# A change to a kernel

A Trainium2 kernel in raw Bass. Each change is traced through the code before it is run; then its result is given, and at the end why.

## The inputs

From the reference program:

~~~python
D_MODEL = 1024
BATCH = 1
SEQ = 256
DEPTH = 2
HEAD_DIM = 64
MLA_HEADS = 6
MLA_NOPE = 64
MLA_ROPE = 32
MLA_V = 64
MLA_Q_RANK = 256
MLA_KV_RANK = 128
ROPE_THETA = 10000.0
MLA_Q_BLOCK = 128
MOBA_HEADS = 6
MOBA_BLOCK = 256
MOBA_TOPK = 3
MOBA_Q_CHUNK = 32
DIL_PATTERNS = ((128, 1), (512, 4), (2048, 16))
DIL_GROUP_HEADS = 4
DIL_HEADS = DIL_GROUP_HEADS * len(DIL_PATTERNS)
N_ALIBI = DIL_HEADS + MOBA_HEADS
N_BRANCHES = 3
D_FF = 2816
NORM_EPS = 1e-6
NEG_INF = -1e30
MLA_IN = MLA_Q_RANK + MLA_KV_RANK + MLA_ROPE
MOBA_IN = 3 * MOBA_HEADS * HEAD_DIM
DIL_IN = 3 * DIL_HEADS * HEAD_DIM
GATE_IN = N_BRANCHES * D_MODEL
IN_COLS = MLA_IN + MOBA_IN + DIL_IN + GATE_IN
MLA_OUT = MLA_HEADS * MLA_V
MOBA_OUT = MOBA_HEADS * HEAD_DIM
DIL_OUT = DIL_GROUP_HEADS * HEAD_DIM
CHUNK = 64
Q_BLOCK = 128
LN_EPS = 1e-5
DEEPNORM_ALPHA = (2 * DEPTH) ** 0.25
DEEPNORM_BETA = (8 * DEPTH) ** -0.25
FFN_RES = 0.5
H_A = 8
HD_A = 64
ROT_A = HD_A // 4
ROPE_THETA_2 = 500000.0
H_B = 16
def setup_inputs(seed=0):
    out = dict(first_inputs(seed))
    for name, value in second_inputs(seed + 1).items():
        if name != "x":
            out[name + "_2"] = value
    return out
def setup_inputs(seed=0):
    import zlib
    import numpy as np
    out = dict(_drawn_inputs(seed))
    spreads = {}
    factors = {'ffn1_norm': 8.0,
     'mix_norm': 8.0,
     'q_norm': 8.0,
     'kv_norm': 8.0,
     'ffn2_norm': 8.0,
     'final_norm': 19.848,
     'gate_bias_2': 8.0,
     'diff_lambda_2': 6.29,
     'diff_subln_g_2': 33.563,
     'ssm_conv_b_2': 8.0,
     'ssm_A_log_2': 28.864,
     'ssm_D_2': 29.92,
     'ssm_norm_g_2': 26.24}
    for name, (base, spread) in spreads.items():
        noise = np.random.default_rng([zlib.crc32(name.encode()), seed]).standard_normal(out[name].shape)
        drawn = base * np.exp(spread * noise) if base else spread * noise
        out[name] = jnp.asarray(drawn.astype(out[name].dtype))
    for name, factor in factors.items():
        out[name] = (out[name] * factor).astype(out[name].dtype)
    return out
~~~

## The kernel

This version passes the check below. Parts that the changes do not touch are left out, as marked.

~~~python
import math
from collections import deque
from contextlib import ExitStack
import numpy as np
import concourse.bass as bass
from concourse import mybir
F32 = mybir.dt.float32
F32R = mybir.dt.float32r
ACT = mybir.ActivationFunctionType
ALU = mybir.AluOpType
AX_X = mybir.AxisListType.X
D = 1024
DFF = 2816
NCH = DFF // 256
NEG = -1e30
PIECE = 1024
BLOCK = 2048
NRAW = 3
NHL = 5
SKEW = 4
N_IN1 = 6944
MIX2 = 11792
QA, KA, VA, ZB, XBC, DTB, QC, KC, VC, GP = (0, 1024, 2048, 3072, 4096, 5632, 5648, 6672, 7696, 8720)
ALPHA = 4.0 ** 0.25
SLOPES = [2.0 ** (-8.0 * i / 18) for i in range(1, 19)]
def plan():
    pieces = []
    def gemm(key, idx, nk, ranges):
        width = sum(c1 - c0 for _, c0, c1 in ranges)
        per = PIECE // width
        for k in range(0, nk, per):
            pieces.append((key, width, [(idx, kt, ranges) for kt in range(k, min(nk, k + per))]))
    def ffn(key, l, gate, up, shift, down):
        for c in range(NCH):
            gemm((key, "up", l, c), (l,), 8,
                 [(gate, 256 * c, 256 * c + 256), (up, shift + 256 * c, shift + 256 * c + 256)])
        gemm((key, "down", l), (l,), 22, [(down, 0, 1024)])
# ... lines 38 to 68 left out
        for key, at in (("qa", QA), ("ka", KA), ("va", VA), ("qc", QC), ("kc", KC), ("vc", VC)):
# ... lines 70 to 81 left out
_Q = [("w_in", 416 + 128 * i) for i in range(6)] + [("w_in", 1568 + 128 * i) for i in range(12)]
QK1 = [[(n, c, c + 128) for n, c in _Q[4 * i:4 * i + 4]] for i in range(5)]
COLS = {}
def cols_plan():
    out, at = [], 0
    for l in (0, 1):
        for name, n in (("ffn1_norm", 8), ("mix_norm", 8), ("q_norm", 2), ("kv_norm", 1), ("ffn2_norm", 8),
                        ("diff_subln_g_2", 1), ("ssm_norm_g_2", 8), ("ssm_conv_w_2", 48), ("ssm_conv_b_2", 12),
                        ("ssm_dt_bias_2", 1), ("ssm_A_log_2", 1)):
            out.append((name, l, at, n))
            COLS[(name, l)] = at
            at += n
    return out, at
_COLS, NCOLS = cols_plan()
VROWS = ["final"] + [(l, n) for l in (0, 1) for n in
                     ("ln1_g", "ln1_b", "gb0", "gb1", "gb2", "ln2_g", "ln2_b", "ln3_g", "ln3_b")]
def place_pieces():
    blocks, cur, used = [], [], 0
    for i, (key, width, kts) in enumerate(plan()):
        n = width * len(kts)
        if used + n > BLOCK:
            blocks.append((cur, used))
            cur, used = [], 0
        cur.append((i, used, n))
        used += n
    blocks.append((cur, used))
    return blocks
class Engine:
    def __init__(self, sem):
        self.sem, self.queue, self.n, self.met = sem, [], 0, {}
    def need(self, *tokens):
        for t in tokens:
            if t is None:
                continue
            if isinstance(t, (list, deque)):
                self.need(*t)
                continue
            sem, v = t
            if self.met.get(id(sem), 0) < v:
                self.met[id(sem)] = v
                self.queue.append(lambda e, sem=sem, v=v: e.wait_ge(sem, v))
    def go(self, fn):
        self.n += 1
        self.queue.append(lambda e, fn=fn: fn(e).then_inc(self.sem, 1))
        return (self.sem, self.n)
    def put(self, fn):
        self.queue.append(fn)
    def run(self, e):
        for fn in self.queue:
            fn(e)
class Pool:
    def __init__(self, bufs):
        self.free = deque((b, []) for b in bufs)
    def get(self):
        return self.free.popleft()
    def put(self, buf, tokens):
        self.free.append((buf, list(tokens)))
class Line:
    def __init__(self, sem, buf):
        self.sem, self.buf, self.n, self.free = sem, buf, 0, []
def bass_two_blocks(nc: bass.Bass, x, wpack, cols, rows, vrows, ident_d, bias_d, msk_d, rope_d, scratch, out):
    ctx = ExitStack()
    with ctx:
        counter = [0]
        def sbuf(shape, dt=F32, scope=ctx):
            counter[0] += 1
            return scope.enter_context(nc.sbuf_tensor(f"t{counter[0]}", shape, dt))
        def sem(name):
            return ctx.enter_context(nc.semaphore(name))
        pe, act, dve, pool = (Engine(sem(n)) for n in ("s_pe", "s_act", "s_dve", "s_pool"))
        sp = Engine(sem("s_sp"))
        psum = [ctx.enter_context(nc.psum_tensor(f"ps{i}", [128, 512], F32)) for i in range(8)]
        mmb, aux = Pool(psum[0:4]), Pool(psum[4:8])
        RAW = [sbuf([128, BLOCK]) for _ in range(NRAW)]
        HI = [sbuf([128, PIECE], F32R) for _ in range(NHL)]
        LO = [sbuf([128, PIECE], F32R) for _ in range(NHL)]
        X = [sbuf([128, D])[:, :] for _ in range(2)]
        XNB = sbuf([128, 2, D])
        XN = [XNB[:, t, :] for t in (0, 1)]
        ident = sbuf([128, 128])
        colt = sbuf([128, NCOLS])
        STAT = sbuf([128, 512])
        stat_at = [0]
        def stat(n):
            if stat_at[0] + n > 512:
                stat_at[0] = 0
            a = STAT[:, stat_at[0]:stat_at[0] + n]
            stat_at[0] += n
            return a
        class XT:
            def __init__(self, nk, scope=ctx):
                self.H = sbuf([128, nk, 256], F32R, scope)
                self.L = sbuf([128, nk, 256], F32R, scope)
                self.tok = [[None, None] for _ in range(nk)]
                self.free = []
        xT = XT(8)
        phalf = sbuf([128, 2])
        t_half = pool.go(lambda e: e.memset(phalf[:, :], -0.5))
        def A(out, in_, func, need=(), scale=1.0, bias=None, accum=None):
            act.need(*need)
            kw = {}
            if bias is not None:
                kw["bias"] = bias
            if accum is not None:
                kw["accum_out"] = accum
            return act.go(lambda e: e.activation(out, in_, func, scale=scale, **kw))
        def TT(out, a, b, op, need=(), eng=None):
            g = eng or dve
            g.need(*need)
            return g.go(lambda e: e.tensor_tensor(out, a, b, op))
        def TS(out, a, s1, s2, op0, op1=None, need=()):
            dve.need(*need)
            if op1 is None:
                return dve.go(lambda e: e.tensor_scalar(out, a, s1, None, op0))
            return dve.go(lambda e: e.tensor_scalar(out, a, s1, s2, op0, op1))
        def STT(out, a, s, b, op0, op1, need=()):
            dve.need(*need)
            return dve.go(lambda e: e.scalar_tensor_tensor(out=out, in0=a, scalar=s, in1=b, op0=op0, op1=op1))
        def RED(out, a, op, need=(), negate=None):
            dve.need(*need)
            return dve.go(lambda e: e.tensor_reduce(out, a, AX_X, op, negate=negate))
        def RCP(out, a, need=()):
            dve.need(*need)
            return dve.go(lambda e: e.reciprocal(out, a))
        def CP(out, a, need=()):
            dve.need(*need)
            return dve.go(lambda e: e.tensor_copy(out, a))
        def mm(out, l, r, start, stop, last=False, skip=False):
            fn = lambda e: e.matmul(out, l, r, start=start, stop=stop, skip_group_check=skip)
            return pe.go(fn) if last else pe.put(fn)
        def tr(out, in_, last=False):
            k = in_.shape[0]
            fn = lambda e: e.transpose(out, in_, ident[0:k, 0:k])
            return pe.go(fn) if last else pe.put(fn)
        def rsqrt(var, need):
            n = var.shape[-1]
            r = stat(n)
            pool.need(t_half, *need)
            return r, pool.go(lambda e: e.tensor_tensor(r, var, phalf[:, 0:n], ALU.pow))
        def bc(ap, n):
            return ap.unsqueeze(2).broadcast_to([ap.shape[0], ap.shape[1], n])
        def bc1(ap, n):
            return ap.unsqueeze(1).broadcast_to([ap.shape[0], n, ap.shape[1]])
        def once(out, in_, name):
            s = sem(name)
            sp.put(lambda e: e.dma_start(out, in_).then_inc(s, 16))
            return (s, 16)
        def load(line, out, in_, need=()):
            sp.need(*line.free, *need)
            line.free = []
            line.n += 1
            sp.put(lambda e: e.dma_start(out, in_).then_inc(line.sem, 16))
            return (line.sem, 16 * line.n)
        pieces = plan()
        blocks = place_pieces()
        dsem = [sem(f"s_w{i}") for i in range(NRAW)]
        where = {}
        offs, at = [], 0
        for b, (ps, used) in enumerate(blocks):
            offs.append(at)
            at += 128 * used
            for i, off, n in ps:
                where[i] = (b, off, n)
        class Stream:
            u = 0
            loaded = 0
            split = [0, 0]
            t_raw = {}
            t_hi = {}
            t_lo = {}
            t_pe = {}
            def load(self):
                b = self.loaded
                if b >= len(blocks):
                    return
                if b >= NRAW:
                    last = blocks[b - NRAW][0][-1][0]
                    if last not in self.t_lo:
                        return
                    sp.need(self.t_hi[last], self.t_lo[last])
                used = blocks[b][1]
                src = wpack[offs[b]:offs[b] + 128 * used].rearrange("(p c) -> p c", p=128)
                dst = RAW[b % NRAW][:, 0:used]
                sp.put(lambda e: e.dma_start(dst, src).then_inc(dsem[b % NRAW], 16))
                self.t_raw[b] = (dsem[b % NRAW], 16 * (b // NRAW + 1))
                self.loaded += 1
            def halve(self, i, part):
                b, off, n = where[i]
                raw = RAW[b % NRAW][:, off:off + n]
                hi, lo = HI[i % NHL][:, 0:n], LO[i % NHL][:, 0:n]
                if part == 0:
                    self.t_hi[i] = A(hi, raw, ACT.Copy, [self.t_raw[b], self.t_pe.get(i - NHL)])
                else:
                    self.t_lo[i] = TT(lo, raw, hi.bitcast(F32), ALU.subtract,
                                      [self.t_raw[b], self.t_hi[i], self.t_pe.get(i - NHL)])
            def ahead(self):
                while self.loaded < len(blocks) and (self.loaded < NRAW or
                                                     blocks[self.loaded - NRAW][0][-1][0] in self.t_lo):
                    self.load()
            def take(self, key, j=0):
                i = self.u + j
                assert pieces[i][0] == key, (pieces[i][0], key)
                self.ahead()
                for part, upto in ((0, self.u + NHL), (1, self.u + NHL - 1)):
                    while self.split[part] < min(len(pieces), upto):
                        self.halve(self.split[part], part)
                        self.split[part] += 1
                        self.ahead()
                assert self.split[1] > i
                _, width, kts = pieces[i]
                return HI[i % NHL], LO[i % NHL], width, [kt for _, kt, _ in kts], [self.t_hi[i], self.t_lo[i]]
            def done(self, tok):
                self.t_pe[self.u] = tok
                self.u += 1
                bg_step()
        S = Stream()
        fibers = deque()
        chain = deque()
        def bg_step():
            while chain:
                try:
                    next(chain[0])
                    break
                except StopIteration:
                    chain.popleft()
            for f in list(fibers):
                try:
                    next(f)
                except StopIteration:
                    fibers.remove(f)
        def bg_drain():
            while fibers or chain:
                bg_step()
        def gemm(key, xt, nk, outs, need=(), mid=None, pre=None, post=None):
            pe.need(*need)
            def rows(piece, t):
                hi, lo, w, kts, ready = piece
                pe.need(*ready)
                sl = slice(128 * t, 128 * t + 128)
                for i, kt in enumerate(kts):
                    pe.need(xt.tok[kt][t])
                    o = i * w
                    for n, (xs, ws) in enumerate(((xt.H, hi), (xt.H, lo), (xt.L, hi))):
                        for ap, c0, c1 in outs[t]:
                            last = n == 2 and i == len(kts) - 1 and c1 == w
                            tok = mm(ap, xs[:, kt, sl], ws[:, o + c0:o + c1], kt == 0 and n == 0,
                                     kt == nk - 1 and n == 2, last)
                return tok
            total = sum(1 for p in pieces[S.u:S.u + 32] if p[0] == key)
            late = min(SKEW, total) if mid else 0
            toks = [None, None]
            for _ in range(total - late):
                piece = S.take(key)
                toks = [rows(piece, t) for t in (0, 1)]
                S.done(toks[1])
            if late:
                for j in range(late):
                    if pre and j == late - 1:
                        pre()
                    toks[0] = rows(S.take(key, j), 0)
                mid(toks[0])
                for j in range(late):
                    if post and j == late - 1:
                        post()
                    toks[1] = rows(S.take(key), 1)
                    S.done(toks[1])
            return toks
        def gemm_w(key, xt, nk, outs, need=()):
            pe.need(*need)
            seen = 0
            while seen < nk:
                hi, lo, w, kts, ready = S.take(key)
                pe.need(*ready)
                for i, kt in enumerate(kts):
                    pe.need(*xt.tok[kt])
                    for m, ap in enumerate(outs):
                        o = i * w + 128 * m
                        for n, (ws, xs) in enumerate(((hi, xt.H), (hi, xt.L), (lo, xt.H))):
                            last = n == 2 and m == len(outs) - 1 and i == len(kts) - 1
                            tok = mm(ap, ws[:, o:o + 128], xs[:, kt, :], kt == 0 and n == 0 and m % 2 == 0,
                                     kt == nk - 1 and n == 2, last, skip=True)
                seen += len(kts)
                S.done(tok)
            return [tok, tok]
        def to_T(src, toks, nk, xt, gain=None, at=0):
            last = None
            for k in range(0, nk, 2):
                m = min(2, nk - k)
                ps, free = aux.get()
                pe.need(*free, *toks)
                for j in range(m):
                    for t in (0, 1):
                        last = tr(ps[:, 256 * j + 128 * t:256 * j + 128 * t + 128],
                                  src[t][:, 128 * (k + j):128 * (k + j) + 128], last=(j == m - 1 and t == 1))
                if gain is None:
                    hi = xt.H[:, at + k:at + k + m, :].rearrange("p a b -> p (a b)")
                    lo = xt.L[:, at + k:at + k + m, :].rearrange("p a b -> p (a b)")
                    t1 = A(hi, ps[:, 0:256 * m], ACT.Copy, [last, xt.free])
                    t2 = TT(lo, ps[:, 0:256 * m], hi.bitcast(F32), ALU.subtract, [last, t1, xt.free])
                else:
                    for j in range(m):
                        t1 = A(xt.H[:, at + k + j, :], ps[:, 256 * j:256 * j + 256], ACT.Copy, [last, xt.free],
                               scale=gain[:, k + j:k + j + 1])
                    for j in range(m):
                        hi, lo = xt.H[:, at + k + j, :], xt.L[:, at + k + j, :]
                        g = gain[:, k + j:k + j + 1]
                        p = ps[:, 256 * j:256 * j + 256]
                        t2 = STT(lo, p, g, hi.bitcast(F32), ALU.mult, ALU.subtract, [last, t1, xt.free])
                for j in range(m):
                    xt.tok[at + k + j] = [[t1, t2], [t1, t2]]
                aux.put(ps, [t1, t2])
            return last
# ... lines 394 to 418 left out
        def col(name, l, n):
            return colt[:, COLS[(name, l)]:COLS[(name, l)] + n]
        state = {"x": [[], []], "xn": [], "rstd": [None, None], "later": [], "second": None, "early": False}
# ... lines 422 to 425 left out
        S.ahead()
        def mean_square(t, halves, eps=1e-6):
            ss, ms = stat(2), stat(1)
            for n in (0, 1):
                a = A(XN[t][:, 512 * n:512 * n + 512], X[t][:, 512 * n:512 * n + 512], ACT.Square,
                      [halves[n], state["xn"]], accum=ss[:, n:n + 1])
            b = TS(ms, ss[:, 0:1], ss[:, 1:2], 1.0 / D, ALU.add, ALU.mult, [a])
            b = TS(ms, ms, eps, None, ALU.add, need=[b])
            return rsqrt(ms, [b])
        VR = [Line(sem(f"s_vr{i}"), None) for i in range(2)]
        vr_at = [0]
        def vrow(name):
            line = VR[vr_at[0] % 2]
            vr_at[0] += 1
            i = VROWS.index(name)
            return line, load(line, line.buf[:, :], vrows[i:i + 1, :].broadcast_to([128, D]))
        def enter_scaled(gain):
            def f(t, halves):
                state["rstd"][t] = mean_square(t, halves)
                state["early"] = True
                def turned():
                    for n in (0, 1):
                        a = turn(X[t], [halves[n], t_id, t_col], t, range(4 * n, 4 * n + 4), xT, gain)
                    state["x"][t] = [*halves, a]
                return turned
            return f
        def enter_rms(gain):
            def f(t, halves):
                r, c = mean_square(t, halves)
                cols_ = [slice(512 * n, 512 * n + 512) for n in (0, 1)]
                a = [TS(XN[t][:, cs], X[t][:, cs], r, None, ALU.mult, need=[c]) for cs in cols_]
                state["rstd"][t] = None
                state["x"][t] = [*halves, *a]
                state["early"] = False
                def turned():
                    for n in (0, 1):
                        b = turn(XN[t], [a[n], t_id, t_col], t, range(4 * n, 4 * n + 4), xT, gain)
                    state["xn"] = [b]
                return turned
            return f
        def turn_x(t, a):
            state["early"] = False
            def turned():
                for n in (0, 1):
                    b = turn(X[t], [a[n], t_id], t, range(4 * n, 4 * n + 4), xT)
                def scale_x():
                    state["x"][t] = [TS(X[t], X[t], ALPHA, None, ALU.mult, need=[*a, b])]
                state["later"].append(scale_x)
            return turned
        def enter_final():
            line, tl = vrow("final")
            def f(t, halves):
                r, c = mean_square(t, halves)
                state["rstd"][t] = None
                a = []
                for n in (0, 1):
                    cs = slice(512 * n, 512 * n + 512)
                    a.append(STT(X[t][:, cs], X[t][:, cs], r, line.buf[:, cs], ALU.mult, ALU.mult, [c, tl]))
                line.free.append(a[1])
                return turn_x(t, a)
            return f
        def enter_ln(g, b):
            (lg, tg), (lb, tb) = vrow(g), vrow(b)
            def f(t, halves):
                st_, mv, ve = stat(12), stat(2), stat(1)
                for n in (0, 1):
# ... lines 492 to 509 left out
        def between(tok=None):
            if state["second"]:
                state["second"]()
            state["second"] = None
        def between_early():
            if state["early"]:
                between()
        def run_later():
            for f in state["later"]:
                f()
            state["later"] = []
        def swiglu(key, l, hT, sring, update):
            def act_half(hb, free, t, bank, tok):
                rs = state["rstd"][t]
                if rs is None:
                    a = A(hb[:, t, :], bank[:, 0:256], ACT.Silu, [tok, *free])
                    th = TT(hb[:, t, :], hb[:, t, :], bank[:, 256:512], ALU.mult, [a, tok])
                else:
                    r, tr_ = rs
                    a = A(hb[:, t, :], bank[:, 0:256], ACT.Silu, [tok, tr_, *free], scale=r)
                    th = STT(hb[:, t, :], bank[:, 256:512], r, hb[:, t, :], ALU.mult, ALU.mult, [a, tok, tr_])
                mmb.put(bank, [th])
                return th
            def turn_later(c, hb, th):
                yield
                ps, free = aux.get()
                pe.need(*free, *th)
                for j in (0, 1):
                    for t in (0, 1):
                        last = tr(ps[:, 256 * j + 128 * t:256 * j + 128 * t + 128],
                                  hb[:, t, 128 * j:128 * j + 128], last=(j == 1 and t == 1))
                hi = hT.H[:, 2 * c:2 * c + 2, :].rearrange("p a b -> p (a b)")
                lo = hT.L[:, 2 * c:2 * c + 2, :].rearrange("p a b -> p (a b)")
                t1 = A(hi, ps[:, :], ACT.Copy, [last])
                t2 = TT(lo, ps[:, :], hi.bitcast(F32), ALU.subtract, [last, t1])
                hT.tok[2 * c] = hT.tok[2 * c + 1] = [[t1, t2], [t1, t2]]
                aux.put(ps, [t1, t2])
                sring.put(hb, [last])
            for c in range(NCH):
                banks, need = two()
                hb, free = sring.get()
                th = []
                def mid(tok):
                    th.append(act_half(hb, free, 0, banks[0], tok))
                    between()
                toks = gemm((key, "up", l, c), xT, 8, [[(b[:, :], 0, 512)] for b in banks], need,
                            mid if c == 0 else None, pre=between_early)
                for t in range(len(th), 2):
                    th.append(act_half(hb, free, t, banks[t], toks[t]))
                f = turn_later(c, hb, th)
                next(f)
                fibers.append(f)
                if c == 1:
                    run_later()
            xT.free = [toks[1]]
            (b01, n01), (b23, n23) = two(), two()
            banks = [b01, b23]
            outs = [[(banks[t][n][:, :], 512 * n, 512 * n + 512) for n in (0, 1)] for t in (0, 1)]
            turned = []
            def post():
                if state["early"]:
                    turned.pop()()
            toks = gemm((key, "down", l), hT, 22, outs, n01 + n23,
                        lambda tok: turned.append(update(0, banks[0], tok)), post=post)
            state["fence"] = [toks[1]]
            if turned:
                turned[0]()
            state["second"] = update(1, banks[1], toks[1])
        def two():
            (a, f), (b, g) = mmb.get(), mmb.get()
            return [a, b], f + g
        def one():
            a, f = mmb.get()
            return [a], f
        def ffn(key, l, then):
            with ExitStack() as ph:
                hT = XT(22, ph)
                sring = Pool([sbuf([128, 2, 256], F32, ph) for _ in range(2)])
                def update(t, banks, tok):
                    halves = []
                    for n in (0, 1):
                        xs = X[t][:, 512 * n:512 * n + 512]
                        halves.append(STT(xs, banks[n][:, :], 0.5, xs, ALU.mult, ALU.add, [tok, *state["x"][t]]))
                        mmb.put(banks[n], [halves[n]])
                    return then(t, halves)
                swiglu(key, l, hT, sring, update)
        def product_out(key, l, then):
            halves = [[], []]
            for n in (0, 1):
                banks, need = two()
                def update(t, tok):
                    xs = X[t][:, 512 * n:512 * n + 512]
                    halves[t].append(TT(xs, xs, banks[t][:, :], ALU.add, [tok, *state["x"][t]]))
                    mmb.put(banks[t], [halves[t][-1]])
                turned = []
                def mid(tok):
                    update(0, tok)
                    turned.append(then(0, halves[0]))
                def post():
                    if state["early"]:
                        turned.pop()()
                toks = gemm((key, l, n), xT, 8, [[(b[:, :], 0, 512)] for b in banks], need, mid if n else None,
                            post=post)
                state["fence"] = [toks[1]]
                if n == 0:
                    update(0, toks[0])
                elif turned:
                    turned[0]()
                update(1, toks[1])
            state["second"] = then(1, halves[1])
        def softmax_scores(S_mm, scale, bias, bias_tok, need, tmp, nm, den, slope=1.0):
            ps, free = aux.get()
            pe.need(*free, *need)
            qT, kT = S_mm
            mm(ps[:, 0:128], qT[:, 0:128], kT[:, 0:128], True, True)
            t0 = mm(ps[:, 128:384], qT[:, 128:256], kT[:, 0:256], True, True, True)
            sm, f2 = tmp.get()
            t1 = STT(sm[:, :], ps[:, 0:384], scale / slope, bias, ALU.mult, ALU.add, [t0, bias_tok, *f2])
            aux.put(ps, [t1])
            RED(nm[:, 0:1], sm[:, 0:128], ALU.max, [t1], negate=True)
# ... lines 630 to 632 left out
            def exps(pr):
                p, f3 = pr.get()
                A(p[:, 0:128], sm[:, 0:128], ACT.Exp, [t2, *f3], scale=slope, bias=nm[:, 0:1], accum=den[:, 0:1])
                t3 = A(p[:, 128:384], sm[:, 128:384], ACT.Exp, scale=slope, bias=nm[:, 1:2], accum=den[:, 1:2])
                tmp.put(sm, [t3])
                return p, t3, den
            return exps, t1
        def turn_probs(p, need, pr, pt):
            ps, free = aux.get()
            pe.need(*free, *need)
            for j in range(3):
                t0 = tr(ps[:, 128 * j:128 * j + 128], p[:, 128 * j:128 * j + 128], last=(j == 2))
            pr.put(p, [t0])
            q, f = pt.get()
            t1 = A(q[:, :], ps[:, 0:384], ACT.Copy, [t0, *f])
            aux.put(ps, [t1])
            return q, t1
        def values(q, t_q, v, dv, pt, need=()):
            ps, free = aux.get()
            pe.need(*free, t_q, *need)
            mm(ps[:, 0:dv], q[:, 0:128], v[0], True, True)
            mm(ps[:, dv:2 * dv], q[:, 128:256], v[0], True, False)
            t0 = mm(ps[:, dv:2 * dv], q[:, 256:384], v[1], False, True, True)
            pt.put(q, [t0])
            return ps, t0
        def mixer1(l, blk, then):
            with ExitStack() as ph:
                QK = sbuf([128, 18, 256], F32, ph)
                V = sbuf([128, 2, 1152], F32, ph)
# ... lines 662 to 664 left out
                Odl = sbuf([128, 2, 256], F32, ph)
                oT = [XT(3, ph) for _ in range(2)]
                tmp = Pool([sbuf([128, 384], F32, ph) for _ in range(2)])
                pr = Pool([sbuf([128, 384], F32, ph) for _ in range(3)])
# ... lines 669 to 672 left out
                fence = state["fence"]
                def finish(o_view, den2, n):
                    def f(ps, t0, need):
                        r = stat(2)
                        a = RCP(r, den2, need)
                        b = TT(o_view, ps[:, 0:2 * n].rearrange("p (t d) -> p t d", t=2), bc(r, n), ALU.mult,
                               [a, t0])
                        aux.put(ps, [b])
                        return b
                    return f
                nmd, dnd = stat(24), stat(24)
                def heads():
                    act.put(lambda e: e.preload_act_table_set("natural_log_exp_and_others"))
                    items = [("mo", h) for h in range(6)] + [("di", h) for h in range(12)]
                    probs, pts = {}, {}
                    for s in range(len(items) + 4):
                        if 0 <= s - 1 < len(items):
                            probs[s - 1] = probs[s - 1](pr)
                        if 0 <= s < len(items):
                            kind, h = items[s]
                            qb, kb = (h // 2, 3 + h // 2) if kind == "mo" else (6 + h // 2, 12 + h // 2)
                            rows_ = slice(64 * (h % 2), 64 * (h % 2) + 64)
                            if kind == "mo":
                                nm, den = stat(2), stat(2)
                            else:
                                nm = nmd.rearrange("p (t h) -> p h t", t=2)[:, h, :]
                                den = dnd.rearrange("p (t h) -> p h t", t=2)[:, h, :]
                            table, slope = (3, SLOPES[12 + h]) if kind == "mo" else (h // 4, SLOPES[h])
                            probs[s], _ = softmax_scores((QK[rows_, qb, :], QK[rows_, kb, :]), 0.125,
                                                         blk["dist"][:, table, :], blk["t_dist"],
# ... lines 703 to 706 left out
                        if 0 <= s - 3 < len(items):
                            kind, h = items[s - 3]
                            q, tq = pts[s - 3]
                            if kind == "mo":
                                v = [V[:, t, 64 * h:64 * h + 64] for t in (0, 1)]
                                nv = [t_v[0, 0], t_v[0, 1]]
                            else:
                                v = [V[:, t, 384 + 64 * h:448 + 64 * h] for t in (0, 1)]
                                nv = [t_v[1 + h // 6, 0], t_v[1 + h // 6, 1]]
                            ps, t0 = values(q, tq, v, 64, pt, nv)
                            if kind == "mo":
                                res["mo"] = finish(Omo[:, :, 64 * h:64 * h + 64], probs[s - 3][2], 64)(
                                    ps, t0, [probs[s - 3][1]])
                            else:
                                t1 = CP(Odn[:, :, 64 * h:64 * h + 64],
                                        ps[:, 0:128].rearrange("p (t d) -> p t d", t=2), [t0])
                                aux.put(ps, [t1])
                                res["dn"] = [t1, probs[s - 3][1]]
                        yield
                        if s % 3 == 2:
                            yield
                    lg, ls = stat(24), stat(24)
                    a = A(lg, dnd, ACT.Ln, res["dn"])
                    b = TT(ls, lg, nmd, ALU.subtract, [a])
                    v4 = lambda ap: ap.rearrange("p (t g h) -> p t g h", t=2, g=3)
                    v4h = lambda ap: ap.rearrange("p (t g h) -> p t h g", t=2, g=3)
                    mx, sm_, e = stat(8), stat(8), stat(24)
                    c = RED(mx.rearrange("p (t h) -> p t h", t=2), v4h(ls), ALU.max, [b])
                    m3 = mx.rearrange("p (t h) -> p t h", t=2)
                    for g in range(3):
                        d = TT(v4(ls)[:, :, g, :], v4(ls)[:, :, g, :], m3, ALU.subtract, [c])
                    a = A(e, ls, ACT.Exp, [d])
                    b = RED(sm_.rearrange("p (t h) -> p t h", t=2), v4h(e), ALU.add, [a])
                    s3 = sm_.rearrange("p (t h) -> p t h", t=2)
                    for g in range(3):
# ... lines 742 to 755 left out
                with ExitStack() as pm:
# ... lines 757 to 765 left out
                    tm = {}
                    def rope(dst, src, t, h, need):
                        cc, ss = blk["rope"][:, t, 0:32], blk["rope"][:, t, 32:64]
                        a3 = ra[:, t, 0:32 * h].rearrange("p (h d) -> p h d", h=h)
                        b3 = rb[:, t, 0:32 * h].rearrange("p (h d) -> p h d", h=h)
                        TT(a3, src, bc1(cc, h), ALU.mult, [*need, blk["t_rope"]])
                        t1 = TT(b3, src, bc1(ss, h), ALU.mult)
                        TT(dst[:, :, 0:16], a3[:, :, 0:16], b3[:, :, 16:32], ALU.subtract, [t1])
                        return TT(dst[:, :, 16:32], a3[:, :, 16:32], b3[:, :, 0:16], ALU.add), t1
# ... lines 775 to 879 left out
                    def v_chunk(j):
                        c0 = 384 * j
                        banks, need = two()
                        tok = gemm(("v1", l, j), xT, 8, [[(b[:, 0:384], 0, 384)] for b in banks], need)
                        for t in (0, 1):
                            dst = V[:, t, c0:c0 + 384]
                            t1 = (A(dst, banks[t][:, 0:384], ACT.Copy, [tok]) if t == 0
                                  else CP(dst, banks[t][:, 0:384], [tok]))
                            t_v[j, t] = t1
                            mmb.put(banks[t], [t1])
                    def all_heads():
                        yield from mla_heads()
                        res["mla_done"] = True
                        to_T([Omla[:, t, :] for t in (0, 1)], [res["mla"]], 3, oT[0])
                        yield from heads()
                        to_T([Odl[:, t, :] for t in (0, 1)], [res["di"]], 2, oT[1])
                    fibers.append(all_heads())
                    for c in (1, 2, 3):
                        qk_chunk(c)
                    v_chunk(0)
                    qk_chunk(4)
                    v_chunk(1)
                    v_chunk(2)
                    assert res["mla_done"]
                G = sbuf([128, 2, 3072], F32, ph)
                gated = set()
                t_g = {}
                for c in range(6):
                    banks, need = two()
                    tok = gemm(("g1", l, c), xT, 8, [[(b[:, :], 0, 512)] for b in banks], need)
                    if not fibers:
                        gated.add(c)
                    for t in (0, 1):
                        t_g[c, t] = A(G[:, t, 512 * c:512 * c + 512], banks[t][:, :],
                                      ACT.Copy if fibers else ACT.Sigmoid, [tok])
                        mmb.put(banks[t], [t_g[c, t]])
                bg_drain()
                order = [(r, nk) for r, _, nk in BR1]
                for r, _ in order:
                    for c in (2 * r, 2 * r + 1):
                        for t in (0, 1):
                            if c not in gated:
                                g = G[:, t, 512 * c:512 * c + 512]
                                t_g[c, t] = A(g, g, ACT.Sigmoid, [t_g[c, t]])
                third = lambda: to_T([Omo[:, t, :] for t in (0, 1)], [res["mo"]], 3, oT[0])
                branches("br1", l, order, [oT[0], oT[1], oT[0]], G, t_g, XN, state["xn"], third)
                product_out("o1", l, then)
        def branches(key, l, order, ots, G, t_g, dst, dfree, third):
            merged = {}
            for i, (r, nk, *_) in enumerate(order):
                for n in (0, 1):
                    banks, need = two()
                    def merge(t, tok):
                        m = dst[t][:, 512 * n:512 * n + 512]
                        g = G[:, t, 1024 * r + 512 * n:1024 * r + 512 * n + 512]
                        if i == 0:
                            a = TT(m, banks[t][:, :], g, ALU.mult, [tok, t_g[2 * r + n, t], dfree])
                            mmb.put(banks[t], [a])
                        else:
                            b = TT(g, banks[t][:, :], g, ALU.mult, [tok, t_g[2 * r + n, t]])
                            mmb.put(banks[t], [b])
                            a = TT(m, m, g, ALU.add, [b, merged[t, n]])
                        merged[t, n] = a
                    late = i == len(order) - 1 and n == 1
                    def mid(tok):
                        merge(0, tok)
                        for t in (0, 1):
                            state["xn"] = [turn(dst[t], [merged[t, 0]], t, range(0, 4), xT)]
                    toks = gemm((key, l, r, n), ots[i], nk, [[(b[:, :], 0, 512)] for b in banks], need,
                                mid if late else None)
                    if not late:
                        merge(0, toks[0])
                    merge(1, toks[1])
                ots[i].free = [toks[1]]
                if i == 0:
                    third()
            for t in (0, 1):
                state["xn"] = [turn(dst[t], [merged[t, 1]], t, range(4, 8), xT)]
        with ExitStack() as b1:
            blk = {}
# ... lines 960 to 978 left out
        def once2(out, in_, name):
            sp.need(*fence_b2)
            return once(out, in_, name)
# ... lines 982 to 994 left out
        def mixer2(l, then):
            lam_init = 0.8 - 0.6 * math.exp(-0.3 * l)
            fence = state["fence"]
            with ExitStack() as ph:
                OA = sbuf([128, 2, 1024], F32, ph)
                OB = sbuf([128, 2, 1024], F32, ph)
                OC = XNB
# ... lines 1002 to 1009 left out
                QKA = R1[:, 0:4096].rearrange("p (a b) -> p a b", a=16)
                VAt = R1[:, 4096:6144].rearrange("p (a b) -> p a b", a=2)
                reg2 = ExitStack()
                Z = XN
                BC = sbuf([128, 4, 256], F32, reg2)
                XD = sbuf([128, 2, 1024], F32, reg2)
                ARS = [sbuf([128, 4, 256], F32, reg2) for _ in range(2)]
                MS = [sbuf([128, 4, 384], F32, reg2) for _ in range(2)]
                CB = sbuf([128, 2, 384], F32, reg2)
                cacc = Pool([sbuf([128, 256], F32, reg2) for _ in range(3)])
                ROT = Pool([sbuf([128, 512], F32, reg2) for _ in range(2)])
# ... lines 1021 to 1045 left out
                def z_post(banks, tok, n):
                    for t in (0, 1):
                        a = A(Z[t][:, 512 * n:512 * n + 512], banks[t][:, :], ACT.Silu, [tok, state["xn"]])
                        mmb.put(banks[t], [a])
                        tk["z", n, t] = a
                    yield
# ... lines 1052 to 1062 left out
                def sums(q):
                    src = scratch[l, 4 * q:4 * q + 4, :].unsqueeze(0).broadcast_to([128, 4, 256])
                    return load(ar_lines[q % 2], ARS[q % 2][:, :, :], src, [tk["scr"]])
                def dts():
# ... lines 1067 to 1082 left out
                    scr_line.n += 1
                    sp.put(lambda e: e.dma_start(scratch[l], arow).then_inc(scr_line.sem, 16))
                    tk["scr"] = (scr_line.sem, 16 * scr_line.n)
                    tk["ar"] = [sums(0), sums(1)]
# ... lines 1087 to 1108 left out
                def conv_tile(ct, src, prev):
                    acc, free = cacc.get()
                    w = colt[:, COLS[("ssm_conv_w_2", l)] + 4 * ct:COLS[("ssm_conv_w_2", l)] + 4 * ct + 4]
                    b = colt[:, COLS[("ssm_conv_b_2", l)] + ct:COLS[("ssm_conv_b_2", l)] + ct + 1]
                    a = A(acc[:, :], src, ACT.Identity, [tk["xbc"], *free, fence, prev], scale=w[:, 3:4], bias=b)
                    for s in (1, 2, 3):
                        a = STT(acc[:, s:256], src[:, 0:256 - s], w[:, 3 - s:4 - s], acc[:, s:256], ALU.mult, ALU.add,
                                [a])
                    return acc, a
                def products_cb():
                    for g in (0, 1):
                        ps, free = aux.get()
                        pe.need(*free, *t_bc)
                        mm(ps[:, 0:256], BC[:, g, 0:128], BC[:, 2 + g, 0:256], True, True)
                        a = mm(ps[:, 256:384], BC[:, g, 128:256], BC[:, 2 + g, 128:256], True, True, True)
                        tk["cb", g] = TT(CB[:, g, :], ps[:, 0:384], tri, ALU.mult, [a, t_tri])
                        aux.put(ps, [tk["cb", g]])
                        yield
# ... lines 1127 to 1157 left out
                def xbc_chunk(c):
                    banks, need = two()
                    outs = [banks[m // 2][:, 256 * (m % 2):256 * (m % 2) + 256] for m in range(4)]
                    tk["xbc"] = gemm_w(("xbc", l, c), xT, 8, outs, need)
                    chain.append(conv_tiles(c, banks, outs))
                for c in (2, 0, 1):
                    xbc_chunk(c)
                def ssd():
# ... lines 1166 to 1168 left out
                    for s in range(4 * 3 + 7):
# ... lines 1170 to 1179 left out
                        M = MS[q % 2]
                        hs = slice(4 * q, 4 * q + 4)
                        if q < 4 and r == 0:
                            AR = ARS[q % 2]
# ... lines 1184 to 1204 left out
                        if r == 0 and 0 <= q < 4:
                            M = MS[q % 2]
# ... lines 1207 to 1233 left out
                def rope_chunk(name, n, base):
                    banks, need = two()
                    tok = gemm((name, l, n), xT, 8, [[(b[:, :], 0, 512)] for b in banks], need)
                    def post():
                        done, bufs = [], []
                        for t in (0, 1):
# ... lines 1240 to 1271 left out
                for n in (0, 1):
                    rope_chunk("ka", n, 8)
                def v_chunk(name, n, dst):
                    banks, need = two()
                    tok = gemm((name, l, n), xT, 8, [[(b[:, :], 0, 512)] for b in banks], need)
                    for t in (0, 1):
                        o = dst[:, t, 512 * n:512 * n + 512]
                        a = A(o, banks[t][:, :], ACT.Copy, [tok]) if t else CP(o, banks[t][:, :], [tok])
                        mmb.put(banks[t], [a])
                        tk[name, n, t] = a
# ... lines 1282 to 1287 left out
                QKC = sbuf([128, 16, 256], F32, reg3)
# ... lines 1289 to 1338 left out
                def qkc_chunk(name, n, base):
                    banks, need = two()
                    outs = [banks[m // 2][:, 256 * (m % 2):256 * (m % 2) + 256] for m in range(4)]
                    tok = gemm_w((name, l, n), xT, 8, outs, need)
                    for j in (0, 1):
                        hh = base + 4 * n + 2 * j
                        o = QKC[:, hh:hh + 2, :].rearrange("p a b -> p (a b)")
                        a = (A(o, banks[j][:, :], ACT.Copy, [tok, *fence2]) if j
                             else CP(o, banks[j][:, :], [tok, *fence2]))
                        mmb.put(banks[j], [a])
                        tk["qkc", hh] = tk["qkc", hh + 1] = a
# ... lines 1350 to 1357 left out
                G = R1[:, :].rearrange("p (a b) -> p a b", a=2)
# ... lines 1359 to 1436 left out
        def dt_gemm(l, ps, need):
# ... lines 1438 to 1449 left out
            return tok
        def store(t, halves):
            ln3(t, halves)
            def f():
                sp.need(*state["x"][t])
                sp.put(lambda e: e.dma_start(out[0, 128 * t:128 * t + 128, :], X[t]).then_inc(s_out, 16))
            return f
        ffn("f2", 1, enter_final())
# ... lines 1458 to 1475 left out
    def three(fn):
        return np.concatenate([fn(q, k), fn(q + 128, k), fn(q + 128, k + 128)], axis=1)
# ... lines 1478 to 1498 left out
def kernel(**inputs):
# ... lines 1500 to 1504 left out
    blocks = place_pieces()
# ... lines 1506 to 1510 left out
        dst = wpack[at:at + 128 * used].reshape(128, used)
# ... lines 1512 to 1536 left out
    args = [nc.dram_tensor(k, v.shape, _mybir.dt.from_np(v.dtype), kind="ExternalInput").ap()
            for k, v in arrays.items()]
    scratch = nc.dram_tensor("scratch", (2, 16, 256), _mybir.dt.float32, kind="Internal").ap()
    out = nc.dram_tensor("out_0", (1, 256, 1024), _mybir.dt.float32, kind="ExternalOutput").ap()
# ... lines 1541 to 1544 left out
~~~

## The check

Each version is built for the chip and then run in the instruction-level simulator with its race detector on. The run must end, and the outputs must be finite and agree with the reference within bounds. A version can fail by a data race, a semaphore race, a deadlock, NaN or inf, wrong values, a read of memory that it has not written, or a refusal by the build. The simulator fills memory that was never written with NaN and refuses most reads of bytes that still belong to an earlier tile.

## Change 1, to the kernel above

~~~diff
--- before.py
+++ after.py
@@ -246,6 +246,7 @@
             u = 0
             loaded = 0
             split = [0, 0]
+            on_pool = set()
             t_raw = {}
             t_hi = {}
             t_lo = {}
@@ -273,7 +274,14 @@
                     self.t_hi[i] = A(hi, raw, ACT.Copy, [self.t_raw[b], self.t_pe.get(i - NHL)])
                 else:
                     self.t_lo[i] = TT(lo, raw, hi.bitcast(F32), ALU.subtract,
-                                      [self.t_raw[b], self.t_hi[i], self.t_pe.get(i - NHL)])
+                                      [self.t_raw[b], self.t_hi[i], self.t_pe.get(i - NHL)],
+                                      pool if i in self.on_pool else dve)
+            def relieve(self):
+                self.on_pool |= {self.u + NHL - 1, self.u + NHL + 1, self.u + NHL + 2}
+                if self.split[0] > self.split[1] == self.u + NHL - 1:
+                    self.halve(self.split[1], 1)
+                    self.split[1] += 1
+                    self.ahead()
             def ahead(self):
                 while self.loaded < len(blocks) and (self.loaded < NRAW or
                                                      blocks[self.loaded - NRAW][0][-1][0] in self.t_lo):
@@ -339,6 +347,8 @@
                     if pre and j == late - 1:
                         pre()
                     toks[0] = rows(S.take(key, j), 0)
+                if post:
+                    S.relieve()
                 mid(toks[0])
                 for j in range(late):
                     if post and j == late - 1:
~~~

### Trace

1. The diff, hunk by hunk.
 - Hunk 1 adds the set `on_pool`, shared on class `Stream`. Only one instance exists.
 - Hunk 2 sends the `lo` subtract of pieces in `on_pool` to `pool`. It touches `RAW[b % 3]`, `HI[i % 5]`, `LO[i % 5]` and semaphore `s_pool`. It adds `relieve`, which marks u+4, u+6 and u+7, may issue lo(u+4), and calls `ahead`.
 - Hunk 3 calls `relieve` between the first-half rows and `mid` when `post` is given. That covers the down gemms and `product_out` with n = 1.

2. Is the moved operation legal? `tensor_tensor` reads RAW and HI and writes LO, all in SBUF, with the same F32R output as before. The Trainium skill bars GpSimd from PSUM, and no PSUM operand is present. This closes.

3. Indices in `relieve`. Take late = 4. The takes for j = 0..3 all see the same u: part 0 goes up to u+5 (exclusive) and part 1 up to u+4. So split = [u+5, u+4], and the guard `split[0] > split[1] == self.u + NHL - 1` holds. lo(u+4) goes to `pool`, and split[1] becomes u+5. In the second loop the take at u wants part 1 below u+4, and at u+1 below u+5, so both issue none. The take at u+2 issues lo(u+5) on DVE, the one at u+3 issues lo(u+6) on `pool`, and the next gemm's first take issues lo(u+7) on `pool`. At the last down gemm of the kernel split[0] = split[1] = len, so the guard is false.

4. Is LO slot (u+4) % 5 free when it is written early? Its old tenant is piece u-1, and the wait is `self.t_pe.get(i - NHL)` = t_pe[u-1], recorded before these takes. RAW arrival and HI are covered by `self.t_raw[b], self.t_hi[i]`. The consumer waits through `pe.need(*ready)`, which carries the `s_pool` token. Slot reuse therefore closes, at (u+4) % 5 and likewise for u+6 and u+7.

5. Who frees RAW? `load` waits only for `sp.need(self.t_hi[last], self.t_lo[last])`, with `last` the final piece of block b-3. A block is 2048 columns and a full piece is 1024, so blocks of full pieces hold two. Formerly every lo came from DVE in strict FIFO, so the last token covered the first piece. Now a block's two subtracts may sit on different engines. Does anything else order them?

6. First site, first down gemm. If the first ffn starts at piece 0 (`plan` is partly left out), up takes 44 pieces, down 22, and u = 62. Pool pieces are 66, 68 and 69. If blocks stay paired, (66,67) is split between pool and DVE, while (68,69) is wholly pool. With an `enter_rms` continuation, `mid` queues `rsqrt` on pool after lo(66), and DVE's `TS(..., need=[c])` waits for it before lo(67). The printed waits would cover that pair.

7. The same pair in `product_out` under `enter_scaled`, which `swiglu`'s `rs` branch serves. `mid` runs DVE `TT`, the ACT squares, two `TS`, then `rsqrt` on pool. Its token goes only to `state["rstd"][t]`, and DVE does not wait on it. DVE lo(u+5) then waits t_raw, t_hi[u+5] and t_pe[u]. PE through piece u has met lo tokens only up to u+3. hi(u+5) on ACT waits t_raw and t_pe[u]. None implies that pool finished lo(u+4). SP then waits t_hi[u+5] and t_lo[u+5] and starts a DMA into the RAW buffer that pool's lo(u+4) reads. The pair (u+4,u+5) has no ordering.

8. Would the other alignment save it? The unseen parts of `plan` decide parity. With (u+3,u+4), SP waits for pool's lo(u+4), which waits t_hi[u+4] and t_pe[u-1]. hi(u+4) was queued before lo(u+3) and does not wait for it. DVE's read of u+3 is uncovered, and the `ahead` inside `relieve` may queue that refill at once. The pair (u+5,u+6) fails alike: pool's lo(u+6) waits t_hi[u+6] and t_pe[u+1], not DVE's lo(u+5). So either parity leaves an uncovered read after `product_out` with `enter_scaled`.

9. Deadlock? Pool's lo(u+4) waits only on a finished PE piece, ACT's hi and an already queued DMA. The later `rsqrt` waits on DVE work that needs no lo(u+4). No cycle shows. Semaphore increments remain one per engine instruction.

10. Left out in whole or part: `plan`, `turn`, `enter_ln`, and the calls choosing each `then`. The finding depends on `enter_scaled` being used, or on an odd alignment at another site. Values would probably be right if pool keeps ahead in time, but no wait guarantees it. The forecast is a data race on RAW, between a weight-refill DMA and an uncovered lo subtract.

Verdict before the run: it fails with a data race (chance of passing: 13 in 100).

### Result

The version failed with a data race.

~~~text
RaceCondition: Single-core race (core 0)
WRITE(t1) without proper synchronization with prior op READ(t1) which is Pool instruction #16, but this WRITE is only synchronized with Pool instructions through #15. The current op is SDMA packets on HWDGE queue of SP (qSPDynamicHW) engines 0,1,2,3,4,5,6,7,8,9,10,11,12,13,14,15 (#82 on engine 0).
Prior Instruction I-11941 :  PL TensorTensor wait:S[s_pe]>=386 out=[dt.float32r@t10_set:[[1024, 128], [1, 1024]]] in=[dt.float32@t1_set:[[2048, 128], [1, 1024]], dt.float32@t5_set:[[1024, 128], [1, 1024]]] op=AluOpType.subtract  update:S[s_pool]++1
Current Instruction I-280 :  SP DMACopy wait:S[s_dve]>=456 out=[dt.float32@t1_set:[[2048, 128], [1, 2048]]] in=[dt.float32@in_w_set+18890752:[[2048, 128], [1, 2048]]] queue=qSPDynamicHW mode=Copy oob_is_err=True cce_op=AluOpType.bypass single_packet=False ant_dge_precooked=True  update:S[s_w0]+=16
~~~

## Trying a fix

Steps 5 and 7 found it. Pool instruction #16 (I-11941) subtracts from t1, `RAW[0]`, into t10, `LO[1]`. I-280 refills t1 after `s_dve` reaches 456, with Pool covered only through #15. SP needs every block member's lo token.

~~~diff
--- before.py
+++ after.py
@@ -260,5 +260,5 @@
                     if last not in self.t_lo:
                         return
-                    sp.need(self.t_hi[last], self.t_lo[last])
+                    sp.need(self.t_hi[last], *[self.t_lo[i] for i, _, _ in blocks[b - NRAW][0]])
                 used = blocks[b][1]
                 src = wpack[offs[b]:offs[b] + 128 * used].rearrange("(p c) -> p c", p=128)
~~~

The lo tokens are created in piece order, so all exist once `last` is in `t_lo`. SP then waits on both engines for mixed blocks in either alignment; ACT's last hi still covers earlier ones in FIFO order. Each added wait names work already queued, so no cycle appears, and no memory or increment is added. The remaining risk is a left-out line that relied on PE learning DVE progress from a lo token now on `s_pool`. Chance of passing: 86 in 100.

The patched version passed the check.

The pass confirms that the missing order was between Pool's subtracts and the refill of RAW; the patched version was not run on a chip. The patch cures the fault: SP now waits for each `lo` token of the old block, whichever engine issued it. `relieve` and `on_pool` stay whole, and nothing of the change is given up. The message does not name the piece at which the failure arose, but its offset into `in_w` tells the block. The forecast's worry about left-out lines did not come true in this check.

## Why change 1 failed

The deciding rule, from the Trainium skill and the message, is that engines are ordered only through semaphores, so one engine's token says nothing of another engine's read, unless the first engine had waited, directly or through others, for that read. Before the change all `lo` subtracts ran on DVE, a strict FIFO according to the Trainium skill, and the last piece's token covered the earlier ones. A chip has the same hole and could overwrite weights still being read. No chip run shows this.

The trace in hindsight. Steps 5 and 7 decided it and hold: the single-token wait, then a block with Pool first and DVE last, which is the direction the message shows. The result settles that such a block is uncovered, and the offset in the message tells which one: 18890752 is 128 times 147584, where block 75 starts, and block 75 refills `RAW[0]` after block 72, pieces 146 and 147. The pair (u+4, u+5) fits, with u = 142; (u+7, u+8) at the other parity, a pair step 8 did not list, does not. Step 8's own pairs, with DVE first and Pool last, are not shown by the failing run; the per-piece waits cover them too. Step 6 rested on the partly left-out `plan`, and step 7 on unseen choices of `then`. The patched version leaves `relieve` in place, and its pass agrees with steps 3, 4 and 9, for the simulator only.

To carry over. When some of a buffer's readers move to another engine, check every wait that stands for all of them through the last one's token, and try each way a block's pieces can split between the engines.
